# A change to a kernel

A Trainium2 kernel in Tile for eight cores. Each change is traced through the code before it is run; then its result is given, and at the end why.

## The inputs

From the reference program:

~~~python
D_MODEL = 1024
BATCH = 1
SEQ = 256
DEPTH = 2
CHUNK = 64
Q_BLOCK = 128
EPS = 1e-6
A_HEADS = 4
A_DK = 64
A_DV = 2 * A_DK
B_HEADS = 4
B_DH = 64
IDX_HEADS = 8
IDX_DIM = 32
DSA_TOPK_MAX = 256
C_HEADS = 4
C_Q_LORA = 256
C_KV_LORA = 128
C_NOPE = 32
C_ROPE = 16
C_DV = 64
ROPE_THETA = 10000.0
REL_BUCKETS = 32
REL_MAX_DIST = 128
N_GROUPS = 4
EXPERTS_PER_GROUP = 8
N_EXPERTS = N_GROUPS * EXPERTS_PER_GROUP
TOP_K_IN_GROUP = 2
D_EXPERT = 512
MOE_BLOCK = 256
IN_SPLITS = (A_HEADS * 2 * A_DK, A_HEADS * 2 * A_DK, A_HEADS * A_DV,
             B_HEADS * B_DH, B_HEADS * B_DH, B_HEADS * B_DH,
             IDX_HEADS * IDX_DIM, IDX_DIM, IDX_HEADS,
             C_Q_LORA, C_KV_LORA, C_ROPE)
D_IN = sum(IN_SPLITS)
D_MIX = A_HEADS * A_DV + B_HEADS * B_DH + C_HEADS * C_DV
kernel_name = "hymba_style_diff_dsa_mla_hiermoe"
_drawn_inputs = setup_float32
def setup_float32(seed: int = 0) -> dict:
    key = jax.random.key(0)
    ks = jax.random.split(key, 24)
    f32 = jnp.float32
    def nrm(k, shape, scale):
        return jax.random.normal(k, shape, f32) * scale
    def gain(k, shape):
        return 1.0 + 0.02 * jax.random.normal(k, shape, f32)
    return {
        "x": nrm(ks[0], (BATCH, SEQ, D_MODEL), 1.0),
        "w_in": nrm(ks[1], (DEPTH, D_MODEL, D_IN), D_MODEL ** -0.5),
        "w_out": nrm(ks[2], (DEPTH, D_MIX, D_MODEL), D_MIX ** -0.5),
        "norm_mix": gain(ks[3], (DEPTH, D_MODEL)),
        "norm_ffn": gain(ks[4], (DEPTH, D_MODEL)),
        "rel_bias": nrm(ks[5], (REL_BUCKETS, A_HEADS + B_HEADS), 0.5),
        "lam_q1": nrm(ks[6], (DEPTH, A_DK), 0.1),
        "lam_k1": nrm(ks[7], (DEPTH, A_DK), 0.1),
        "lam_q2": nrm(ks[8], (DEPTH, A_DK), 0.1),
        "lam_k2": nrm(ks[9], (DEPTH, A_DK), 0.1),
        "diff_subln": gain(ks[10], (DEPTH, A_DV)),
        "mla_q_norm": gain(ks[11], (DEPTH, C_Q_LORA)),
        "mla_kv_norm": gain(ks[12], (DEPTH, C_KV_LORA)),
        "w_uq": nrm(ks[13], (DEPTH, C_Q_LORA, C_HEADS * (C_NOPE + C_ROPE)), C_Q_LORA ** -0.5),
        "w_ukv": nrm(ks[14], (DEPTH, C_KV_LORA, C_HEADS * (C_NOPE + C_DV)), C_KV_LORA ** -0.5),
        "w_group": nrm(ks[15], (DEPTH, D_MODEL, N_GROUPS), D_MODEL ** -0.5),
        "b_group": nrm(ks[16], (DEPTH, N_GROUPS), 0.01),
        "w_expert": nrm(ks[17], (DEPTH, D_MODEL, N_EXPERTS), D_MODEL ** -0.5),
        "b_expert": nrm(ks[18], (DEPTH, N_EXPERTS), 0.01),
        "w_gate": nrm(ks[19], (DEPTH, N_EXPERTS, D_MODEL, D_EXPERT), D_MODEL ** -0.5),
        "w_up": nrm(ks[20], (DEPTH, N_EXPERTS, D_MODEL, D_EXPERT), D_MODEL ** -0.5),
        "w_down": nrm(ks[21], (DEPTH, N_EXPERTS, D_EXPERT, D_MODEL), D_EXPERT ** -0.5),
        "norm_final": gain(ks[22], (D_MODEL,)),
    }
def setup_float32(seed=0):
    import zlib
    import numpy as np
    out = dict(_drawn_inputs(seed))
    spreads = {}
    factors = {'mla_q_norm': 4.51,
     'mla_kv_norm': 3.78,
     'b_group': 4.081,
     'b_expert': 3.679,
     'norm_final': 8.009,
     'lam_q2': 4.663}
    for name, (base, spread) in spreads.items():
        noise = np.random.default_rng([zlib.crc32(name.encode()), seed]).standard_normal(out[name].shape)
        drawn = base * np.exp(spread * noise) if base else spread * noise
        out[name] = __import__('jax').numpy.asarray(drawn.astype(out[name].dtype))
    for name, factor in factors.items():
        out[name] = (out[name] * factor).astype(out[name].dtype)
    return out
def setup_inputs():
    return {k: jnp.asarray(v).astype(jnp.bfloat16) for k, v in setup_float32(0).items()}
~~~

## The kernel

This version passes the check below. Parts that the changes do not touch are left out, as marked.

~~~python
import math
import numpy as np
import ml_dtypes
from concourse import mybir
import concourse.bass as bass
import concourse.tile as tile
BF = mybir.dt.bfloat16
F32 = mybir.dt.float32
HF = mybir.dt.float16
I32 = mybir.dt.int32
Op = mybir.AluOpType
AF = mybir.ActivationFunctionType
AX = mybir.AxisListType
GROUPS = [list(range(8))]
NEG = -1.0e30
EPS = 1e-6
RING = 14
DEPTH_OUT = 3
def input_shard_spec():
    ax = ("core_a", "core_b", "hbm")
    return {
        "w_gate": (None, ax, None, None),
        "w_up": (None, ax, None, None),
        "w_down": (None, ax, None, None),
    }
def _bucket(rel):
    half, exact = 16, 8
    ret = np.where(rel > 0, half, 0)
    n = np.abs(rel)
    nf = np.maximum(n, 1).astype(np.float32)
    large = exact + (
        np.log(nf / np.float32(exact)).astype(np.float32) / np.float32(math.log(128 / exact)) * np.float32(half - exact)
    ).astype(np.int32)
    large = np.minimum(large, half - 1)
    return ret + np.where(n < exact, n, large)
def _consts():
    p = np.arange(128)
    c = {}
    c["ident"] = np.eye(128)
    c["flip"] = np.eye(128)[::-1]
    c["upper"] = (p[:, None] < p[None, :]).astype(np.float64)
    c["ones"] = np.ones((128, 128))
    r, t = p // 16, p % 16
    m = np.arange(32)
    c["sely"] = ((r[:, None] % 2 == m[None, :] // 16) & (t[:, None] == m[None, :] % 16)).astype(np.float64)
    c["selm"] = (t[:, None] == np.arange(16)[None, :]).astype(np.float64)
    c["iota1"] = np.broadcast_to(np.arange(1, 33), (128, 32))
    off, parts, pos = {}, [], 0
    for k, v in c.items():
        off[k] = (pos, v.shape[1])
        parts.append(v)
        pos += v.shape[1]
    packed = np.concatenate(parts, axis=1).astype(ml_dtypes.bfloat16)
    q = np.arange(256)
    mask = np.where((q[None, :] // 64) <= (q[:, None] // 64), 0.0, NEG).astype(ml_dtypes.bfloat16)
    ang = q[:, None].astype(np.float32) * (10000.0 ** (-np.arange(0, 16, 2, dtype=np.float32) / 16))[None, :]
    cos, sin = np.cos(ang), np.sin(ang)
    rope = np.concatenate([cos, cos, -sin, sin], axis=1).astype(np.float32)
    g = np.arange(128)
    tok = np.stack([32 * (g // 16) + 16 * h + g % 16 for h in range(2)])
    oh = np.zeros((2, 32, 512), dtype=ml_dtypes.bfloat16)
    for h in range(2):
        oh[h, _bucket(np.arange(512) - 255 - 16 * h), np.arange(512)] = 1.0
    return packed, off, oh, mask[tok[:, ::-1]], rope[tok], rope.reshape(2, 128, 32)
def kernel(tc, ins, outs):
    nc = tc.nc
    packed, coff, ohc, maskc, ropeqc, ropekc = _consts()
    dconst = nc.inline_tensor(packed, name="cpack")
    doh = nc.inline_tensor(ohc, name="coh")
    dmask = nc.inline_tensor(maskc, name="cmask")
    dropeq = nc.inline_tensor(ropeqc, name="cropeq")
    dropek = nc.inline_tensor(ropekc, name="cropek")
    emask_np = (np.arange(128)[:, None] // 32 == np.arange(4)[None, :]).astype(np.float32)
    pid = nc.sync.partition_id()
    half, hd = pid % 2, pid // 2
    vpid = nc.vector.partition_id()
    vhalf = vpid % 2
    import contextlib
    with contextlib.ExitStack() as st:
        cst = st.enter_context(tc.sbuf_pool(name="cst", bufs=1))
        wp = st.enter_context(tc.sbuf_pool(name="wp", bufs=1))
        ring = st.enter_context(tc.sbuf_pool(name="ring", bufs=RING))
        wk = st.enter_context(tc.sbuf_pool(name="wk", bufs=1))
        w2 = st.enter_context(tc.sbuf_pool(name="w2", bufs=1))
        psp = st.enter_context(tc.psum_pool(name="psp", bufs=8))
        dr = st.enter_context(tc.tile_pool(name="dr", bufs=1, space=bass.MemoryType.DRAM))
        def bank(shape=(128, 512), dt=F32):
            return psp.tile(list(shape), dt, name="bank", tag="bank")
        dep = mybir.DependencyInfo(mybir.DependencyClass.Sync, mybir.DependencyReason.DATA)
        chain = []
        def chained(out, in_):
            d = nc.sync.dma_start(out=out, in_=in_)
            if len(chain) >= DEPTH_OUT:
                tc.add_manual_dep(d.ins, chain[-DEPTH_OUT].ins.name, dep, reason="pace")
            chain.append(d)
        def plain(o, i):
            nc.sync.dma_start(out=o, in_=i)
        x = ins["x"]
        xt = wk.tile([128, 2, 1024], BF, name="xt", tag="bigx")
        for j in range(2):
            plain(xt[:, j, :], x[0][128 * j : 128 * j + 128, :])
        cb = cst.tile([128, packed.shape[1]], BF, name="cb")
        nc.scalar.dma_start(out=cb[:], in_=dconst[:, :])
        C = {k: cb[:, o : o + n] for k, (o, n) in coff.items()}
        ident = C["ident"]
        gmx = cst.tile([16, 128], BF, name="gmx")
        nc.scalar.dma_start(out=gmx[:], in_=ins["norm_mix"][:, :].flatten().rearrange("(r c) -> r c", c=128))
        mhalf = cst.tile([128, 4], F32, name="mhalf")
        nc.gpsimd.memset(mhalf[:], -0.5)
        warm = cst.tile([128, 1], F32, name="warm")
        nc.scalar.activation(warm[:], mhalf[:, 0:1], AF.Exp)
        wz, wqk, wob, wuq, wukv, wr_b = {}, {}, {}, {}, {}, {}
        def load_attn_weights(l, dma):
            wv = ins["w_in"][l].rearrange("(k p) f -> p k f", p=128)
            wz[l] = wp.tile([128, 8, 888], BF, name="wz", tag="wz")
            wqk[l] = wp.tile([128, 8, 384], BF, name="wqk", tag="wqk")
            dma(wz[l][:, :, 0:296], wv[:, :, 2304:2600])
            dma(wz[l][:, :, 296:696], wv[:, :, 2600:3000])
            dma(wz[l][:, :, 696:824], wv[:, :, bass.ds(hd * 128 + 1024, 128)])
            dma(wqk[l][:, :, 0:128], wv[:, :, bass.ds(hd * 128, 128)])
            dma(wqk[l][:, :, 128:256], wv[:, :, bass.ds(hd * 128 + 512, 128)])
            dma(wqk[l][:, :, 256:320], wv[:, :, bass.ds(hd * 64 + 1536, 64)])
            dma(wqk[l][:, :, 320:384], wv[:, :, bass.ds(hd * 64 + 1792, 64)])
            dma(wz[l][:, :, 824:888], wv[:, :, bass.ds(hd * 64 + 2048, 64)])
            wuq[l] = wp.tile([128, 2, 48], BF, name="wuq", tag="wuq")
            dma(wuq[l][:], ins["w_uq"][l].rearrange("(k p) f -> p k f", p=128)[:, :, bass.ds(hd * 48, 48)])
            wukv[l] = wp.tile([128, 96], BF, name="wukv", tag="wukv")
            dma(wukv[l][:], ins["w_ukv"][l][:, bass.ds(hd * 96, 96)])
        def load_out_weights(l, dma):
            wob[l] = wp.tile([128, 2, 1024], BF, name="wob", tag="wob")
            dma(wob[l][:, 0, :], ins["w_out"][l][bass.ds(hd * 128, 128), :])
            dma(wob[l][0:64, 1, :], ins["w_out"][l][bass.ds(hd * 64 + 512, 64), :])
            dma(wob[l][64:128, 1, :], ins["w_out"][l][bass.ds(hd * 64 + 768, 64), :])
            wr_b[l] = wp.tile([128, 8, 36], BF, name="wrb", tag="wrb")
            dma(wr_b[l][:, :, 0:4], ins["w_group"][l].rearrange("(k p) f -> p k f", p=128))
            dma(wr_b[l][:, :, 4:36], ins["w_expert"][l].rearrange("(k p) f -> p k f", p=128))
        load_attn_weights(0, plain)
        xo = wk.tile([32, 1024], BF, name="xo", tag="xrow")
        plain(xo[:], x[0][bass.ds(pid * 32, 32), :])
        oht = cst.tile([32, 512], BF, name="oht")
        plain(oht[:], doh[bass.ds(half, 1), :, :].rearrange("o p f -> (o p) f"))
        tab = cst.tile([32, 2], BF, name="tab")
        with nc.allow_non_contiguous_dma("tiny table columns"):
            plain(tab[:, 0:1], ins["rel_bias"][:, bass.ds(hd, 1)])
            plain(tab[:, 1:2], ins["rel_bias"][:, bass.ds(hd + 4, 1)])
        maskt = cst.tile([128, 256], BF, name="maskt")
        plain(maskt[:], dmask[bass.ds(half, 1), :, :].rearrange("o p f -> (o p) f"))
        gst = cst.tile([32, 128], BF, name="gst")
        def rows(name, r0, n):
            src = ins[name]
            flat = src[:, :].flatten() if len(src.shape) == 2 else src[:]
            plain(gst[r0 : r0 + n, :], flat.rearrange("(r c) -> r c", c=128))
        rows("mla_q_norm", 26, 4)
        rows("mla_kv_norm", 30, 2)
        rows("norm_ffn", 0, 16)
        rows("norm_final", 16, 8)
        rows("diff_subln", 24, 2)
        ropeq = cst.tile([128, 32], F32, name="ropeq")
        plain(ropeq[:], dropeq[bass.ds(half, 1), :, :].rearrange("o p f -> (o p) f"))
        ropek = cst.tile([128, 2, 32], F32, name="ropek")
        plain(ropek[:], dropek[:, :, :].rearrange("j p f -> p j f"))
        lamt = wk.tile([128, 4, 128], BF, name="lamt", tag="hh")
        for i, n in enumerate(("lam_q1", "lam_k1", "lam_q2", "lam_k2")):
            plain(lamt[:, i, :], ins[n][:, :].flatten().partition_broadcast(128))
        rbias = cst.tile([32, 2, 36], BF, name="rbias")
        for l in range(2):
            plain(rbias[:, l, 0:4], ins["b_group"][l].partition_broadcast(32))
            plain(rbias[:, l, 4:36], ins["b_expert"][l].partition_broadcast(32))
        identh = cst.tile([128, 128], HF, name="identh")
        nc.gpsimd.tensor_copy(identh[:], ident)
        gTm = cst.tile([128, 16], F32, name="gTm")
# ... lines 172 to 175 left out
        hT = wk.tile([128, 256, 8], HF, name="hT", tag="hT")
        junk = wk.tile([128, 2, 1024], BF, name="junk", tag="ypart")
        tps = []
        for j in range(2):
            ssx = wk.tile([128, 1], F32, name=f"ssx{j}")
# ... lines 181 to 184 left out
            rx = wk.tile([128, 1], F32, name=f"rx{j}")
            nc.gpsimd.tensor_scalar(rx[:], ssx[:], EPS, 0.0, Op.add, Op.add)
            rx2 = wk.tile([128, 1], F32, name=f"rx2{j}")
            nc.gpsimd.tensor_tensor(rx2[:], rx[:], mhalf[:, 0:1], Op.pow)
            dgx = wk.tile([128, 128], HF, name=f"dgx{j}")
            nc.vector.tensor_scalar(dgx[:], identh[:], rx2[:], 0.0, Op.mult, Op.add)
            for q4 in range(2):
                tp = bank((128, 4, 128))
                for k in range(4):
                    nc.tensor.matmul(tp[:, k, :], lhsT=xt[:, j, 512 * q4 + 128 * k : 512 * q4 + 128 * k + 128], rhs=dgx[:], start=True, stop=True)
                nd = 4 if q4 == 0 else 2
                ks = slice(4 * q4, 4 * q4 + nd)
                nc.vector.tensor_tensor(
                    hT[:, 128 * j : 128 * j + 128, ks].rearrange("p t k -> p k t"),
                    tp[:, 0:nd, :],
                    g_mix[0][:, ks].unsqueeze(2).to_broadcast([128, nd, 128]),
                    Op.mult,
                )
                for k in range(nd, 4):
                    kk = 4 * q4 + k
                    nc.scalar.activation(hT[:, 128 * j : 128 * j + 128, kk], tp[:, k, :], AF.Identity, scale=g_mix[0][:, kk : kk + 1])
        xT = wk.tile([128, 8, 32], F32, name="xT0")
        tpo = bank((128, 8, 32), BF)
        for k in range(8):
            nc.tensor.transpose(tpo[:, k, :], xo[:, 128 * k : 128 * k + 128], ident[0:32, 0:32])
        nc.scalar.copy(xT[:], tpo[:])
        gT = cst.tile([128, 32], F32, name="gT")
        gps = bank((128, 32), BF)
        nc.tensor.transpose(gps[:, :], gst[:, :], ident[0:32, 0:32])
        nc.vector.tensor_copy(gT[:], gps[:, :])
        g_ffn = [gT[:, 8 * l : 8 + 8 * l] for l in range(2)]
# ... lines 216 to 218 left out
        iota1f = cst.tile([128, 32], F32, name="iota1f")
        nc.gpsimd.tensor_copy(iota1f[:], C["iota1"])
        onesf = cst.tile([128, 128], F32, name="onesf")
        nc.gpsimd.memset(onesf[:], 1.0)
        iota32 = cst.tile([32, 32], F32, name="iota32")
        nc.gpsimd.tensor_scalar(iota32[:], C["iota1"][0:32, :], -1.0, 0.0, Op.add, Op.add)
        identf = cst.tile([128, 128], F32, name="identf")
        nc.gpsimd.tensor_copy(identf[:], ident)
        oneh = cst.tile([128, 1], HF, name="oneh")
        nc.gpsimd.memset(oneh[:], 1.0)
        lam_init = [0.8 - 0.6 * math.exp(-0.3 * l) for l in range(2)]
        nlam = cst.tile([128, 2], F32, name="nlam")
        g_sub = cst.tile([128, 2], F32, name="g_sub")
        lp = wk.tile([128, 2, 128], F32, name="lp", tag="xgf")
        ls = cst.tile([128, 2, 2], F32, name="ls")
        nc.gpsimd.tensor_tensor(lp[:, 0, :], lamt[:, 0, :], lamt[:, 1, :], Op.mult)
        nc.gpsimd.tensor_tensor(lp[:, 1, :], lamt[:, 2, :], lamt[:, 3, :], Op.mult)
        nc.vector.tensor_reduce(ls[:], lp[:].rearrange("p a (l d) -> p a l d", l=2), AX.X, Op.add)
        le = cst.tile([128, 2, 2], F32, name="le")
        nc.scalar.activation(le[:], ls[:], AF.Exp)
        ld = cst.tile([128, 2], F32, name="ld")
# ... lines 240 to 243 left out
        rbf = cst.tile([32, 2, 36], F32, name="rbf")
        nc.gpsimd.tensor_copy(rbf[:], rbias[:])
        qsc = 48.0 ** -0.5
        bp = bank((2, 512))
        nc.tensor.matmul(bp[:, :], lhsT=tab[:], rhs=oht[:], start=True, stop=True)
        bvt = cst.tile([2, 512], BF, name="bvt")
        nc.vector.tensor_copy(bvt[:], bp[:, :])
        scr = dr.tile([2, 512], BF, name="scr")
        nc.sync.dma_start(out=scr[:, :], in_=bvt[:])
        biasT = cst.tile([128, 2, 256], BF, name="biasT")
        for i in range(2):
            v = scr[i, 16:272]
            v = bass.AP(v.tensor, v.offset, [[32, 8], [1, 16], [1, 256]])
            nc.sync.dma_start(out=biasT[:, i, :], in_=v)
        biasA = cst.tile([128, 256], BF, name="biasA")
        nc.gpsimd.tensor_tensor(biasA[:], biasT[:, 0, :], maskt[:], Op.add)
        wexp = {}
        def load_expert(l, kind, e):
            t = ring.tile([128, 4096], BF, name="we", tag="we")
            wexp[(l, kind, e)] = t
            k = 4 if kind == "w_down" else 8
            src = ins[kind][l, e].rearrange("(k p) f -> p (k f)" if False else "(k p) f -> p k f", p=128)
            v = t[:].rearrange("p (k f) -> p k f", k=k)
            hk = k // 2
            chained(v[:, 0:hk, :], src[:, 0:hk, :])
            chained(v[:, hk:k, :], src[:, hk:k, :])
# ... lines 270 to 275 left out
        def softmax_rows(ps, pname):
            nm = w2.tile([128, 1], F32, name=pname + "nm")
            nc.vector.tensor_reduce(nm[:], ps, AX.X, Op.max, negate=True)
            pe = w2.tile([128, 256], HF, name=pname + "pe")
            sm = w2.tile([128, 1], F32, name=pname + "sm")
            nc.scalar.activation(pe[:], ps, AF.Exp, bias=nm[:], accum_out=sm[:])
            rs = w2.tile([128, 1], F32, name=pname + "rs")
            nc.vector.reciprocal(rs[:], sm[:])
            return pe, rs
        def transpose_p(src, name):
            tps = bank((128, 2, 128), HF)
            for j in range(2):
                nc.tensor.transpose(tps[:, j, :], src[:, 128 * j : 128 * j + 128], identh[:])
            o = w2.tile([128, 2, 128], HF, name=name)
            return tps, o
        def attention(l, hT):
            hk = [hT[:, :, k] for k in range(8)]
            hq = wk.tile([128, 8, 8, 16], HF, name="hq", tag="th")
            hv = hT[:].rearrange("p (r u) k -> p r u k", u=32)
            nc.vector.tensor_copy(hq[:, 0:4].rearrange("p k r t -> p r t k"), hv[:, :, bass.ds(vhalf * 16, 16), 0:4])
            nc.vector.tensor_copy(hq[:, 4:8].rearrange("p k r t -> p r t k"), hv[:, :, bass.ds(vhalf * 16, 16), 4:8])
            hql = [hq[:, k, :, :].rearrange("p r t -> p (r t)") for k in range(8)]
            wik4 = wk.tile([128, 8, 4, 32], BF, name="wik4", tag="xsel")
            nc.scalar.copy(wik4[:], wz[l][:, :, 256:288].unsqueeze(2).to_broadcast([128, 8, 4, 32]))
            wkr = wk.tile([128, 8, 16], BF, name="wkr", tag="wkr")
            nc.gpsimd.tensor_copy(wkr[:, :, 0:8], wz[l][:, :, 688:696])
            nc.gpsimd.tensor_copy(wkr[:, :, 8:16], wz[l][:, :, 680:688])
            wuqg = wk.tile([128, 2, 64], HF, name="wuqg", tag="wuqg")
# ... lines 304 to 307 left out
            wukvg = wk.tile([128, 96], HF, name="wukvg", tag="wukvg")
# ... lines 309 to 312 left out
            ikT = wk.tile([128, 256], HF, name="ikT", tag="ikT")
# ... lines 314 to 317 left out
            iw = wk.tile([128, 8], F32, name="iw", tag="iw")
# ... lines 319 to 323 left out
            iqT = wk.tile([128, 2, 128], HF, name="iqT", tag="iqT")
            nc.vector.tensor_copy(iqT[:], ps_iq[:])
            dg = wk.tile([128, 4, 128], HF, name="dg", tag="ysl")
            for i, h in enumerate((0, 4, 2, 6)):
                nc.gpsimd.tensor_scalar(dg[:, i, :], ident, iw[:, h : h + 1], 0.0, Op.mult, Op.add)
            rl = wk.tile([128, 4, 2, 256], HF, name="rl", tag="yq")
            for h in range(4):
                pd = bank((128, 2, 256))
                for tt in range(2):
                    nc.tensor.matmul(pd[:, tt, :], lhsT=iqT[32 * h : 32 * h + 32, tt, :], rhs=ikT[32 * h : 32 * h + 32, :], start=True, stop=True, tile_position=(32 * h, 0))
                if h % 2 == 0:
                    nc.scalar.activation(rl[:, h], pd[:], AF.Relu)
# ... lines 336 to 344 left out
            cT = wk.tile([128, 4, 128], HF, name="cT", tag="cT")
            nc.scalar.copy(cT[:].rearrange("p a b -> p (a b)"), ps_c[:, :])
            csq = wk.tile([128, 4, 128], HF, name="csq", tag="csq")
            nc.scalar.activation(csq[:, 0:2, :], ps_c[:, 0:256], AF.Square, scale=1.0 / 16.0)
            nc.scalar.activation(csq[:, 2:4, :], ps_c[:, 256:512], AF.Square, scale=128.0 ** -0.5)
            psc = bank((128, 256))
            nc.tensor.matmul(psc[:, :], lhsT=C["flip"], rhs=maskt[:], start=True, stop=False)
            n = 0
            for h in (1, 0, 3, 2):
                for tt in range(2):
                    lt = dg[:, h + tt, :] if h % 2 == 0 else identh[:]
                    n += 1
                    nc.tensor.matmul(psc[:, :], lhsT=lt, rhs=rl[:, h, tt, :], start=False, stop=n == 8)
            vv = wk.tile([128, 2, 192], HF, name="vv", tag="vv")
            pvs = []
            for j in range(2):
# ... lines 361 to 367 left out
                pvs.append(pv)
            pc = bank((128, 264))
            for f in range(2):
                nc.tensor.matmul(pc[:, 256:257], lhsT=csq[:, f, :], rhs=oneh[:, 0:1], start=f == 0, stop=f == 1)
            for j in range(2):
                nc.tensor.matmul(pc[:, 257 + j : 258 + j], lhsT=csq[:, 2 + j, :], rhs=oneh[:, 0:1], start=True, stop=True)
            for f in range(2):
                nc.tensor.matmul(pc[:, 0:64], lhsT=cT[:, f, :], rhs=wuqg[:, f, :], start=f == 0, stop=f == 1)
            for j in range(2):
                nc.tensor.matmul(pc[:, 64 + 96 * j : 160 + 96 * j], lhsT=cT[:, 2 + j, :], rhs=wukvg[:], start=True, stop=True)
            sc = [wk.tile([128, 256], F32, name=f"sc{i}", tag=f"sc{i}") for i in range(2)]
            m8 = wk.tile([128, 8, 8], F32, name="m8", tag="m8")
            state = [psc[:, :], 0]
            def rounds(n):
                for _ in range(n):
                    cur, r = state
                    nc.vector.max(m8[:, r, :], cur)
                    nc.vector.match_replace(sc[r % 2][:], m8[:, r, :], cur, -3.0e38)
                    state[0], state[1] = sc[r % 2][:], r + 1
            rounds(1)
            ce = wk.tile([128, 4], F32, name="ce", tag="ce")
            nc.vector.tensor_scalar(ce[:, 0:3], pc[:, 256:259], EPS, 0.0, Op.add, Op.add)
            cr = wk.tile([128, 4], F32, name="cr", tag="cr")
            nc.gpsimd.tensor_tensor(cr[:, 0:3], ce[:, 0:3], mhalf[:, 0:3], Op.pow)
            kq = wk.tile([128, 2, 48], HF, name="kq", tag="kq")
            rk = w2.tile([128, 2, 32], F32, name="rk")
            for j in range(2):
                nc.scalar.copy(vv[:, j, :], pvs[j][:, 16:208])
                nc.vector.tensor_tensor(rk[:, j, 0:16], pvs[j][:, 0:16], ropek[:, j, 0:16], Op.mult)
                nc.vector.tensor_tensor(rk[:, j, 16:32], pvs[j][:, 208:224], ropek[:, j, 16:32], Op.mult)
            nc.gpsimd.tensor_tensor(kq[:, :, 32:48], rk[:, :, 0:16], rk[:, :, 16:32], Op.add)
            ps_k = bank((128, 256))
            for k in range(8):
                nc.tensor.matmul(ps_k[:, :], lhsT=wqk[l][:, k, 128:256], rhs=hk[k], start=k == 0, stop=k == 7)
            kAT = wk.tile([128, 256], HF, name="kAT", tag="kAT")
# ... lines 403 to 406 left out
            qAT = wk.tile([128, 128], HF, name="qAT", tag="qAT")
            nc.scalar.activation(qAT[:], ps_q[:], AF.Identity, scale=0.125)
            plA = []
            for m in range(2):
                pl = bank((128, 256))
                nc.tensor.matmul(pl[:, :], lhsT=C["flip"], rhs=biasA[:], start=True, stop=False)
                nc.tensor.matmul(pl[:, :], lhsT=qAT[64 * m : 64 * m + 64, :], rhs=kAT[64 * m : 64 * m + 64, :], start=False, stop=True, tile_position=(64 * m, 0))
                plA.append(pl)
            rounds(1)
            qq = wk.tile([128, 48], HF, name="qq", tag="qq")
            vC = wk.tile([128, 2, 64], HF, name="vC", tag="vC")
            rq = w2.tile([128, 32], F32, name="rq")
            nc.vector.scalar_tensor_tensor(rq[:], pc[:, 32:64], cr[:, 0:1], ropeq[:], Op.mult, Op.mult)
            nc.scalar.activation(qq[:, 0:32], pc[:, 0:32], AF.Identity, scale=cr[:, 0:1])
            nc.gpsimd.tensor_tensor(qq[:, 32:48], rq[:, 0:16], rq[:, 16:32], Op.add)
            for j in range(2):
                nc.scalar.activation(kq[:, j, 0:32], pc[:, 64 + 96 * j : 96 + 96 * j], AF.Identity, scale=cr[:, 1 + j : 2 + j])
            tpk = bank((128, 3, 128), HF)
            for j in range(2):
                nc.tensor.transpose(tpk[0:48, 1 + j, :], kq[:, j, :], identh[:])
            nc.tensor.transpose(tpk[0:48, 0, :], qq[:], identh[:])
            qkT = wk.tile([48, 3, 128], HF, name="qkT", tag="qkT")
            nc.scalar.copy(qkT[:], tpk[0:48])
            rounds(1)
            nmA = [w2.tile([128, 1], F32, name=f"nmA{m}") for m in range(2)]
            peA = [w2.tile([128, 256], HF, name=f"peA{m}") for m in range(2)]
            smA = w2.tile([128, 2], F32, name="smA")
            for m in range(2):
                nc.vector.tensor_reduce(nmA[m][:], plA[m][:, :], AX.X, Op.max, negate=True)
                nc.scalar.activation(peA[m][:], plA[m][:, :], AF.Exp, bias=nmA[m][:], accum_out=smA[:, m : m + 1])
            for j in range(2):
                nc.scalar.activation(vC[:, j, :], pc[:, 96 + 96 * j : 160 + 96 * j], AF.Identity, scale=cr[:, 1 + j : 2 + j])
            plc = bank((128, 256))
            nc.tensor.matmul(plc[:, :], lhsT=C["flip"], rhs=maskt[:], start=True, stop=False)
            nc.tensor.matmul(plc[:, :], lhsT=qkT[:, 0, :], rhs=qkT[:, 1:3, :].rearrange("p a b -> p (a b)"), start=False, stop=True)
            ps_bk = bank((64, 256))
            for k in range(8):
# ... lines 444 to 448 left out
            rsA = w2.tile([128, 2], F32, name="rsA")
            nc.vector.reciprocal(rsA[:], smA[:])
            nmC = w2.tile([128, 1], F32, name="nmC")
            nc.vector.tensor_reduce(nmC[:], plc[:, :], AX.X, Op.max, negate=True)
            c1 = w2.tile([128, 1], F32, name="c1")
            nc.vector.tensor_tensor(c1[:], rsA[:, 1:2], nlam[:, l : l + 1], Op.mult)
            peC = w2.tile([128, 256], HF, name="peC")
            smC = w2.tile([128, 1], F32, name="smC")
            nc.scalar.activation(peC[:], plc[:, :], AF.Exp, bias=nmC[:], accum_out=smC[:])
            t1 = w2.tile([128, 256], HF, name="t1")
            nc.gpsimd.tensor_scalar(t1[:], peA[1][:], c1[:], 0.0, Op.mult, Op.add)
            kBT = wk.tile([64, 256], HF, name="kBT", tag="kBT")
            nc.scalar.copy(kBT[:], ps_bk[:])
            qBT = wk.tile([64, 128], HF, name="qBT", tag="qBT")
            nc.scalar.activation(qBT[:], ps_bq[:], AF.Identity, scale=0.125)
            rounds(1)
            aw = wk.tile([128, 256], HF, name="aw", tag="aw")
            nc.vector.scalar_tensor_tensor(aw[:], peA[0][:], rsA[:, 0:1], t1[:], Op.mult, Op.add)
            rsC = w2.tile([128, 1], F32, name="rsC")
            nc.vector.reciprocal(rsC[:], smC[:])
            pCn = wk.tile([128, 256], HF, name="pCn", tag="pCn")
# ... lines 470 to 475 left out
            an = w2.tile([128, 1], F32, name="an")
            jk3 = w2.tile([128, 128], HF, name="jk2")
            nc.scalar.activation(jk3[:], po[:], AF.Square, scale=128.0 ** -0.5, accum_out=an[:])
            an2 = w2.tile([128, 1], F32, name="an2")
            nc.gpsimd.tensor_scalar(an2[:], an[:], EPS, 0.0, Op.add, Op.add)
            an3 = w2.tile([128, 1], F32, name="an3")
# ... lines 482 to 487 left out
            plb = bank((128, 256))
            nc.tensor.matmul(plb[:, :], lhsT=C["flip"], rhs=biasT[:, 1, :], start=True, stop=False)
            nc.tensor.matmul(plb[:, :], lhsT=qBT[:], rhs=kBT[:], start=False, stop=False)
            oA = wk.tile([128, 128], HF, name="oA", tag="oA")
            nc.scalar.activation(oA[:], po[:], AF.Identity, scale=an3[:])
            mixA = wk.tile([128, 128], HF, name="mixA", tag="mixA")
# ... lines 494 to 496 left out
            mixB = wk.tile([128, 128], HF, name="mixB", tag="mixB")
            nc.scalar.copy(mixB[64:128, :], pbc[64:128, :])
            rounds(3)
            selb = wk.tile([128, 256], BF, name="selb", tag="selb")
            nc.vector.tensor_scalar(selb[:], state[0], -2.0e38, NEG, Op.is_gt, Op.mult)
            nc.tensor.matmul(plb[:, :], lhsT=ident, rhs=selb[:], start=False, stop=True)
            pB, rB = softmax_rows(plb[:, :], "B")
            pBn = wk.tile([128, 256], HF, name="pBn", tag="pBn")
            nc.vector.tensor_scalar(pBn[:], pB[:], rB[:], 0.0, Op.mult, Op.add)
            pys = [bank() for _ in range(2)]
            for f in range(2):
                nc.tensor.matmul(pys[f][:, :], lhsT=mixA[:], rhs=wob[l][:, 0, 512 * f : 512 * f + 512], start=True, stop=False)
            tps, bTT = transpose_p(pBn[:], "pBT")
            nc.vector.tensor_copy(bTT[:, 0, :], tps[:, 0, :])
# ... lines 511 to 514 left out
            yp = wk.tile([128, 1024], HF, name="yp", tag="t2")
            for f in range(2):
                nc.tensor.matmul(pys[f][:, :], lhsT=mixB[:], rhs=wob[l][:, 1, 512 * f : 512 * f + 512], start=False, stop=True)
                (nc.scalar.copy if f == 0 else nc.vector.tensor_copy)(yp[:, 512 * f : 512 * f + 512], pys[f][:, :])
            yr = wk.tile([128, 1024], HF, name="yr", tag="yr")
            with tc.collective(replica_groups=GROUPS, shared_outs=[yr[:]], sems=1) as cc:
                (rv,) = cc.sems
                inc = cc.remote_dma_broadcast_einops(yr[:], yp[:], remote_sem=rv, rearrange="R (S t) f -> S (R t) f")
                cc.wait_inc(rv, inc, acquire=[yr[:]])
            return yr
        def moe(l, yr, xT):
            wrf = wk.tile([128, 8, 36], F32, name="wrf", tag="wrf")
            nc.gpsimd.tensor_copy(wrf[:], wr_b[l][:])
            px = bank((128, 8, 32))
            for k in range(8):
                nc.tensor.matmul(px[:, k, :], lhsT=yr[:, 128 * k : 128 * k + 128], rhs=C["sely"], start=True, stop=True)
            x2 = wk.tile([128, 8, 32], F32, name=f"x2_{l}")
            nc.vector.tensor_tensor(x2[:], px[:], xT[:], Op.add)
            xg = wk.tile([128, 8, 32], F32, name="xgf", tag="xgf")
            nc.vector.tensor_tensor(xg[:], x2[:], g_ffn[l].unsqueeze(2).to_broadcast([128, 8, 32]), Op.mult)
            xgb = wk.tile([128, 8, 32], BF, name="xgb", tag="xgb")
            nc.scalar.copy(xgb[:], xg[:])
            sq = wk.tile([128, 8, 32], BF, name="sq", tag="sq")
# ... lines 538 to 541 left out
            xrow = wk.tile([32, 1024], BF, name="xrow", tag="xrow")
            nc.vector.tensor_copy(xrow[:, 0:512], prow[:, 0:512])
            nc.scalar.copy(xrow[:, 512:1024], prow[:, 512:1024])
            xa = wk.tile([128, 2, 1024], BF, name="xa", tag="bigx")
            with tc.collective(replica_groups=GROUPS, shared_outs=[xa[:]], sems=1) as cc:
                (rv,) = cc.sems
                inc = cc.remote_dma_broadcast_einops(xa[:], xrow[:], remote_sem=rv, repeat="R (h t) f -> S (R t) h f", sizes={"h": 2})
# ... lines 549 to 552 left out
            G = wk.tile([32, 33], F32, name="G", tag="G")
            ms = w2.tile([32, 1], F32, name="ms")
# ... lines 555 to 559 left out
            lg = wk.tile([32, 48], F32, name="lg", tag="lg")
            nc.gpsimd.memset(lg[:, 36:40], -3.0e38)
            nc.vector.scalar_tensor_tensor(lg[:, 0:36], pr2[:, 0:36], G[:, 32:33], rbf[:, l, :], Op.mult, Op.add)
            gl8 = wk.tile([32, 8], F32, name="gl8", tag="gl8")
            nc.gpsimd.memset(gl8[:, 4:8], -3.0e38)
            nc.vector.tensor_copy(gl8[:, 0:4], lg[:, 0:4])
            gm = wk.tile([32, 8], F32, name="gm", tag="gm")
            gi = wk.tile([32, 8], mybir.dt.uint32, name="gi", tag="gi")
            nc.vector.max(gm[:], gl8[:])
            nc.vector.max_index(gi[:], gm[:], gl8[:])
            gne = wk.tile([32, 4], F32, name="gne", tag="gne")
            nc.vector.tensor_tensor(gne[:], gi[:, 0:1].to_broadcast([32, 4]), iota32[:, 0:4], Op.not_equal)
            ngm = wk.tile([32, 1], F32, name="ngm", tag="ngm")
            nc.vector.tensor_scalar(ngm[:], gm[:, 0:1], -1.0, 0.0, Op.mult, Op.add)
            ge = wk.tile([32, 4], F32, name="ge", tag="ge")
            gs = wk.tile([32, 1], F32, name="gs", tag="gs")
            nc.scalar.activation(ge[:], lg[:, 0:4], AF.Exp, bias=ngm[:], accum_out=gs[:])
            el = wk.tile([32, 4, 8], F32, name="el", tag="el")
            nc.vector.scalar_tensor_tensor(el[:], gne[:].unsqueeze(2).to_broadcast([32, 4, 8]), -1.0e30, lg[:, 4:36].rearrange("p (g e) -> p g e", g=4), Op.mult, Op.add)
            em = wk.tile([32, 8], F32, name="em", tag="em")
            ei = wk.tile([32, 8], mybir.dt.uint32, name="ei", tag="ei")
            elf = el[:].rearrange("p g e -> p (g e)")
            nc.vector.max(em[:], elf)
            e2 = wk.tile([32, 1], F32, name="e2", tag="e2")
            nc.scalar.activation(e2[:], em[:, 0:1], AF.Exp, bias=em[:, 1:2], scale=-1.0)
            nc.vector.max_index(ei[:], em[:], elf)
            o1 = wk.tile([32, 32], F32, name="o1", tag="o1")
            nc.vector.tensor_tensor(o1[:], ei[:, 0:1].to_broadcast([32, 32]), iota32[:], Op.is_equal)
            o2 = wk.tile([32, 32], F32, name="o2", tag="o2")
            nc.vector.tensor_tensor(o2[:], ei[:, 1:2].to_broadcast([32, 32]), iota32[:], Op.is_equal)
            dn = wk.tile([32, 1], F32, name="dn", tag="dn")
            nc.vector.scalar_tensor_tensor(dn[:], e2[:], 1.0, gs[:], Op.add, Op.mult)
            o3 = wk.tile([32, 32], F32, name="o3", tag="o3")
            nc.vector.scalar_tensor_tensor(o3[:], o2[:], e2[:], o1[:], Op.mult, Op.add)
            g1 = wk.tile([32, 1], F32, name="g1", tag="g1")
            nc.vector.reciprocal(g1[:], dn[:])
            nc.vector.tensor_scalar(G[:, 0:32], o3[:], g1[:], 0.0, Op.mult, Op.add)
            GA = wk.tile([128, 2, 33], F32, name="GA", tag="GA")
            with tc.collective(replica_groups=GROUPS, shared_outs=[GA[:]], sems=1) as cc:
                (rv,) = cc.sems
                inc = cc.remote_dma_broadcast_einops(GA[:], G[:], remote_sem=rv, repeat="R (h t) f -> S (R t) h f", sizes={"h": 2})
                cc.wait_inc(rv, inc, acquire=[GA[:]])
            mk = wk.tile([128, 2, 4], BF, name="mk", tag="mk")
            nc.vector.tensor_scalar(mk[:], GA[:, :, bass.ds(vpid * 4, 4)], 0.0, 0.0, Op.is_gt, Op.add)
            gmy = wk.tile([128, 2, 4], F32, name="gmy", tag="gmy")
            nc.vector.tensor_copy(gmy[:], GA[:, :, bass.ds(vpid * 4, 4)])
            rhl = wk.tile([128, 2, 2], BF, name="rhl", tag="rhl")
            nc.vector.tensor_copy(rhl[:, :, 0:1], GA[:, :, 32:33])
            nc.vector.tensor_tensor(rhl[:, :, 1:2], GA[:, :, 32:33], rhl[:, :, 0:1], Op.subtract)
            prk = bank((128, 16))
            nc.tensor.matmul(prk[:, 0:4], lhsT=C["upper"], rhs=mk[:, 0, :], start=True, stop=True)
            nc.tensor.matmul(prk[:, 4:8], lhsT=C["ones"], rhs=mk[:, 0, :], start=True, stop=False)
            nc.tensor.matmul(prk[:, 4:8], lhsT=C["upper"], rhs=mk[:, 1, :], start=False, stop=True)
            nc.tensor.matmul(prk[:, 8:12], lhsT=C["ones"], rhs=mk[:, 0, :], start=True, stop=False)
            nc.tensor.matmul(prk[:, 8:12], lhsT=C["ones"], rhs=mk[:, 1, :], start=False, stop=True)
            rm = wk.tile([128, 8], F32, name="rm", tag="rm")
            nc.vector.scalar_tensor_tensor(rm[:], prk[:, 0:8], 1.0, mk[:].rearrange("p j e -> p (j e)"), Op.add, Op.mult)
            cmax = wk.tile([128, 1], I32, name="cmax", tag="cmax")
            nc.vector.tensor_reduce(cmax[:], prk[:, 8:12], AX.X, Op.max)
            ypart = wk.tile([128, 2, 1024], BF, name="ypart", tag="ypart")
            def moe_round(first):
                D = wk.tile([128, 8, 32], BF, name="D", tag="D")
                nc.vector.tensor_tensor(D[:], iota1f[:].unsqueeze(1).to_broadcast([128, 8, 32]), rm[:].unsqueeze(2).to_broadcast([128, 8, 32]), Op.is_equal)
                Dv = D[:].rearrange("p (j e) s -> p j (e s)", j=2)
                DG = wk.tile([128, 8, 32], BF, name="DG", tag="DG")
                nc.vector.tensor_tensor(DG[:], D[:], gmy[:].rearrange("p j e -> p (j e)").unsqueeze(2).to_broadcast([128, 8, 32]), Op.mult)
                DGv = DG[:].rearrange("p (j e) s -> p j (e s)", j=2)
                xs = [bank((128, 4, 128)) for _ in range(2)]
# ... lines 628 to 630 left out
                xsel = wk.tile([128, 8, 128], BF, name="xsel", tag="xsel")
# ... lines 632 to 636 left out
                rs = wk.tile([128, 1], F32, name="rslot", tag="rslot")
                nc.vector.tensor_reduce(rs[:], prs[:, :], AX.X, Op.add)
                rsh = wk.tile([128, 1], F32, name="rsh", tag="rsh")
                nc.vector.tensor_scalar(rsh[:], rs[:], 0.5, 0.0, Op.mult, Op.add)
                rs2 = wk.tile([128, 1], F32, name="rs2", tag="rs2")
# ... lines 642 to 645 left out
                DT = wk.tile([128, 2, 128], BF, name="DT", tag="DT")
# ... lines 647 to 652 left out
                th = wk.tile([128, 512], F32, name="th", tag="th")
                nc.scalar.activation(th[:], pg[:, :], AF.Tanh, scale=rsh[:])
                t2 = wk.tile([128, 512], F32, name="t2", tag="t2")
                nc.vector.scalar_tensor_tensor(t2[:], th[:], 1.0, pg[:, :], Op.add, Op.mult)
                hh = wk.tile([128, 512], BF, name="hh", tag="hh")
# ... lines 658 to 661 left out
                hTm = wk.tile([128, 4, 128], BF, name="hTm", tag="hTm")
                nc.vector.tensor_copy(hTm[:, 0:2, :], thp[:, 0:2, :])
                nc.scalar.copy(hTm[:, 2:4, :], thp[:, 2:4, :])
                ysl = wk.tile([128, 1024], BF, name="ysl", tag="ysl")
# ... lines 666 to 686 left out
            yq = wk.tile([128, 2, 1024], BF, name="yq", tag="yq")
# ... lines 688 to 695 left out
            x3 = wk.tile([128, 8, 32], F32, name=f"x3_{l}")
            nc.vector.tensor_tensor(x3[:], px[:], x2[:], Op.add)
            return x3
        def rstd_rows(xv):
            sq = wk.tile([128, 8, 32], BF, name="sq3", tag="sq")
            nc.scalar.activation(sq[:], xv[:], AF.Square)
            pr = bank((32, 4))
            for k in range(8):
                nc.tensor.matmul(pr[:, 0:1], lhsT=sq[:, k, :], rhs=C["ones"][:, 0:1], start=k == 0, stop=k == 7)
            ms = w2.tile([32, 1], F32, name="ms")
            nc.vector.tensor_scalar(ms[:], pr[:, 0:1], 1.0 / 1024.0, EPS, Op.mult, Op.add)
            r = w2.tile([32, 1], F32, name="rr")
            nc.gpsimd.tensor_tensor(r[:], ms[:], mhalf[0:32, 0:1], Op.pow)
            return r
# ... lines 710 to 718 left out
        dgr = wk.tile([32, 32], F32, name="dgr")
# ... lines 720 to 722 left out
        xg = wk.tile([128, 8, 32], F32, name="xgf", tag="xgf")
        nc.vector.tensor_tensor(xg[:], x3[:], g_mix[1].unsqueeze(2).to_broadcast([128, 8, 32]), Op.mult)
        ho = wk.tile([128, 32, 8], HF, name="ho")
        nc.vector.tensor_tensor(ho[:].rearrange("p t k -> p k t"), xg[:], pbr[:, :].unsqueeze(1).to_broadcast([128, 8, 32]), Op.mult)
        hT1 = wk.tile([128, 256, 8], HF, name="hT1", tag="hT")
# ... lines 728 to 734 left out
        xg = wk.tile([128, 8, 32], F32, name="xgf", tag="xgf")
        nc.vector.tensor_tensor(xg[:], x5[:], g_fin.unsqueeze(2).to_broadcast([128, 8, 32]), Op.mult)
        r = rstd_rows(x5)
        orow = wk.tile([32, 1024], BF, name="orow")
# ... lines 739 to 746 left out
        oa = wk.tile([128, 2, 1024], BF, name="oa", tag="bigx")
# ... lines 748 to 756 left out
~~~

## The check

Each version is built for the chip and then run in the instruction-level simulator with its race detector on. The run must end, and the outputs must be finite and agree with the reference within bounds. A version can fail by a data race, a semaphore race, a deadlock, NaN or inf, wrong values, a read of memory that it has not written, or a refusal by the build. The simulator fills memory that was never written with NaN and refuses most reads of bytes that still belong to an earlier tile. Tile gives a tile its slot at its first write; tiles of one tag take their slots in the order in which the code first writes them, while other ready work may be reordered; a deadlock over slots is found when the kernel is built. The race detector takes semaphore waits and drains, with what follows from them, as order. Queue order serves between TensorE's matmuls and transposes, except in the row-tile case below; on another engine it does not order a compute instruction's write after an earlier compute instruction's read, whatever the distance. It also counts as data races, when nothing orders them, two engines on one PSUM bank and 32-partition quadrant, reads included; two matmuls from different row tiles of one tiling mode into one bank and quadrant; and two Pool instructions in which different Q7 cores both read or both write the same 16 partitions, the cores being counted from each operand's start partition. A wait on an engine's compute instruction covers its earlier compute instructions. Most reads of SBUF or PSUM bytes last written under another tensor's name are refused, padding included.

## Change 1, to the kernel above

~~~diff
--- before.py
+++ after.py
@@ -50,7 +50,6 @@
         off[k] = (pos, v.shape[1])
         parts.append(v)
         pos += v.shape[1]
-    packed = np.concatenate(parts, axis=1).astype(ml_dtypes.bfloat16)
     q = np.arange(256)
     mask = np.where((q[None, :] // 64) <= (q[:, None] // 64), 0.0, NEG).astype(ml_dtypes.bfloat16)
     ang = q[:, None].astype(np.float32) * (10000.0 ** (-np.arange(0, 16, 2, dtype=np.float32) / 16))[None, :]
@@ -58,19 +57,20 @@
     rope = np.concatenate([cos, cos, -sin, sin], axis=1).astype(np.float32)
     g = np.arange(128)
     tok = np.stack([32 * (g // 16) + 16 * h + g % 16 for h in range(2)])
-    oh = np.zeros((2, 32, 512), dtype=ml_dtypes.bfloat16)
+    hc = np.zeros((2, 128, 832), dtype=ml_dtypes.bfloat16)
+    hc[:, :, 0:256] = mask[tok[:, ::-1]]
+    hc[:, :, 256:320] = np.ascontiguousarray(rope[tok]).view(ml_dtypes.bfloat16)
     for h in range(2):
-        oh[h, _bucket(np.arange(512) - 255 - 16 * h), np.arange(512)] = 1.0
-    return packed, off, oh, mask[tok[:, ::-1]], rope[tok], rope.reshape(2, 128, 32)
+        hc[h, _bucket(np.arange(512) - 255 - 16 * h), 320 + np.arange(512)] = 1.0
+    ropek = np.ascontiguousarray(rope.reshape(2, 128, 32).transpose(1, 0, 2)).reshape(128, 64)
+    off["ropek"] = (pos, 128)
+    parts = [v.astype(ml_dtypes.bfloat16) for v in parts] + [ropek.view(ml_dtypes.bfloat16)]
+    return np.concatenate(parts, axis=1), off, hc
 def kernel(tc, ins, outs):
     nc = tc.nc
-    packed, coff, ohc, maskc, ropeqc, ropekc = _consts()
+    packed, coff, hconst = _consts()
     dconst = nc.inline_tensor(packed, name="cpack")
-    doh = nc.inline_tensor(ohc, name="coh")
-    dmask = nc.inline_tensor(maskc, name="cmask")
-    dropeq = nc.inline_tensor(ropeqc, name="cropeq")
-    dropek = nc.inline_tensor(ropekc, name="cropek")
-    emask_np = (np.arange(128)[:, None] // 32 == np.arange(4)[None, :]).astype(np.float32)
+    dhalf = nc.inline_tensor(hconst, name="chalf")
     pid = nc.sync.partition_id()
     half, hd = pid % 2, pid // 2
     vpid = nc.vector.partition_id()
@@ -103,6 +103,7 @@
         nc.scalar.dma_start(out=cb[:], in_=dconst[:, :])
         C = {k: cb[:, o : o + n] for k, (o, n) in coff.items()}
         ident = C["ident"]
+        ropek = C["ropek"].bitcast(F32).rearrange("p (j f) -> p j f", j=2)
         gmx = cst.tile([16, 128], BF, name="gmx")
         nc.scalar.dma_start(out=gmx[:], in_=ins["norm_mix"][:, :].flatten().rearrange("(r c) -> r c", c=128))
         mhalf = cst.tile([128, 4], F32, name="mhalf")
@@ -135,37 +136,33 @@
             dma(wr_b[l][:, :, 0:4], ins["w_group"][l].rearrange("(k p) f -> p k f", p=128))
             dma(wr_b[l][:, :, 4:36], ins["w_expert"][l].rearrange("(k p) f -> p k f", p=128))
         load_attn_weights(0, plain)
+        tab = cst.tile([32, 2], BF, name="tab")
+        with nc.allow_non_contiguous_dma("tiny table columns"):
+            plain(tab[:].unsqueeze(2), ins["rel_bias"][:, :].rearrange("b (g h) -> b g h", g=2)[:, :, bass.ds(hd, 1)])
+        hc = cst.tile([128, 832], BF, name="hc")
+        plain(hc[:], dhalf[bass.ds(half, 1), :, :].rearrange("o p f -> (o p) f"))
+        maskt = hc[:, 0:256]
+        ropeq = hc[:, 256:320].bitcast(F32)
+        oht = hc[0:32, 320:832]
         xo = wk.tile([32, 1024], BF, name="xo", tag="xrow")
         plain(xo[:], x[0][bass.ds(pid * 32, 32), :])
-        oht = cst.tile([32, 512], BF, name="oht")
-        plain(oht[:], doh[bass.ds(half, 1), :, :].rearrange("o p f -> (o p) f"))
-        tab = cst.tile([32, 2], BF, name="tab")
-        with nc.allow_non_contiguous_dma("tiny table columns"):
-            plain(tab[:, 0:1], ins["rel_bias"][:, bass.ds(hd, 1)])
-            plain(tab[:, 1:2], ins["rel_bias"][:, bass.ds(hd + 4, 1)])
-        maskt = cst.tile([128, 256], BF, name="maskt")
-        plain(maskt[:], dmask[bass.ds(half, 1), :, :].rearrange("o p f -> (o p) f"))
         gst = cst.tile([32, 128], BF, name="gst")
+        lamt = wk.tile([128, 4, 128], BF, name="lamt", tag="hh")
+        rbias = cst.tile([32, 2, 36], BF, name="rbias")
         def rows(name, r0, n):
             src = ins[name]
             flat = src[:, :].flatten() if len(src.shape) == 2 else src[:]
-            plain(gst[r0 : r0 + n, :], flat.rearrange("(r c) -> r c", c=128))
-        rows("mla_q_norm", 26, 4)
-        rows("mla_kv_norm", 30, 2)
-        rows("norm_ffn", 0, 16)
-        rows("norm_final", 16, 8)
-        rows("diff_subln", 24, 2)
-        ropeq = cst.tile([128, 32], F32, name="ropeq")
-        plain(ropeq[:], dropeq[bass.ds(half, 1), :, :].rearrange("o p f -> (o p) f"))
-        ropek = cst.tile([128, 2, 32], F32, name="ropek")
-        plain(ropek[:], dropek[:, :, :].rearrange("j p f -> p j f"))
-        lamt = wk.tile([128, 4, 128], BF, name="lamt", tag="hh")
-        for i, n in enumerate(("lam_q1", "lam_k1", "lam_q2", "lam_k2")):
-            plain(lamt[:, i, :], ins[n][:, :].flatten().partition_broadcast(128))
-        rbias = cst.tile([32, 2, 36], BF, name="rbias")
-        for l in range(2):
-            plain(rbias[:, l, 0:4], ins["b_group"][l].partition_broadcast(32))
-            plain(rbias[:, l, 4:36], ins["b_expert"][l].partition_broadcast(32))
+            nc.gpsimd.dma_start(out=gst[r0 : r0 + n, :], in_=flat.rearrange("(r c) -> r c", c=128))
+        def small_loads():
+            rows("mla_q_norm", 26, 4)
+            rows("mla_kv_norm", 30, 2)
+            rows("norm_ffn", 0, 16)
+            rows("norm_final", 16, 8)
+            rows("diff_subln", 24, 2)
+            for i, n in enumerate(("lam_q1", "lam_k1", "lam_q2", "lam_k2")):
+                nc.gpsimd.dma_start(out=lamt[:, i, :], in_=ins[n][:, :].flatten().partition_broadcast(128))
+            nc.gpsimd.dma_start(out=rbias[:, :, 0:4], in_=ins["b_group"][:, :].partition_broadcast(32))
+            nc.gpsimd.dma_start(out=rbias[:, :, 4:36], in_=ins["b_expert"][:, :].partition_broadcast(32))
         identh = cst.tile([128, 128], HF, name="identh")
         nc.gpsimd.tensor_copy(identh[:], ident)
         gTm = cst.tile([128, 16], F32, name="gTm")
@@ -203,6 +200,7 @@
                 for k in range(nd, 4):
                     kk = 4 * q4 + k
                     nc.scalar.activation(hT[:, 128 * j : 128 * j + 128, kk], tp[:, k, :], AF.Identity, scale=g_mix[0][:, kk : kk + 1])
+        small_loads()
         xT = wk.tile([128, 8, 32], F32, name="xT0")
         tpo = bank((128, 8, 32), BF)
         for k in range(8):
@@ -245,7 +243,7 @@
         nc.gpsimd.tensor_copy(rbf[:], rbias[:])
         qsc = 48.0 ** -0.5
         bp = bank((2, 512))
-        nc.tensor.matmul(bp[:, :], lhsT=tab[:], rhs=oht[:], start=True, stop=True)
+        nc.tensor.matmul(bp[:, :], lhsT=tab[:], rhs=oht, start=True, stop=True)
         bvt = cst.tile([2, 512], BF, name="bvt")
         nc.vector.tensor_copy(bvt[:], bp[:, :])
         scr = dr.tile([2, 512], BF, name="scr")
@@ -256,7 +254,7 @@
             v = bass.AP(v.tensor, v.offset, [[32, 8], [1, 16], [1, 256]])
             nc.sync.dma_start(out=biasT[:, i, :], in_=v)
         biasA = cst.tile([128, 256], BF, name="biasA")
-        nc.gpsimd.tensor_tensor(biasA[:], biasT[:, 0, :], maskt[:], Op.add)
+        nc.gpsimd.tensor_tensor(biasA[:], biasT[:, 0, :], maskt, Op.add)
         wexp = {}
         def load_expert(l, kind, e):
             t = ring.tile([128, 4096], BF, name="we", tag="we")
@@ -348,7 +346,7 @@
             nc.scalar.activation(csq[:, 0:2, :], ps_c[:, 0:256], AF.Square, scale=1.0 / 16.0)
             nc.scalar.activation(csq[:, 2:4, :], ps_c[:, 256:512], AF.Square, scale=128.0 ** -0.5)
             psc = bank((128, 256))
-            nc.tensor.matmul(psc[:, :], lhsT=C["flip"], rhs=maskt[:], start=True, stop=False)
+            nc.tensor.matmul(psc[:, :], lhsT=C["flip"], rhs=maskt, start=True, stop=False)
             n = 0
             for h in (1, 0, 3, 2):
                 for tt in range(2):
@@ -416,7 +414,7 @@
             qq = wk.tile([128, 48], HF, name="qq", tag="qq")
             vC = wk.tile([128, 2, 64], HF, name="vC", tag="vC")
             rq = w2.tile([128, 32], F32, name="rq")
-            nc.vector.scalar_tensor_tensor(rq[:], pc[:, 32:64], cr[:, 0:1], ropeq[:], Op.mult, Op.mult)
+            nc.vector.scalar_tensor_tensor(rq[:], pc[:, 32:64], cr[:, 0:1], ropeq, Op.mult, Op.mult)
             nc.scalar.activation(qq[:, 0:32], pc[:, 0:32], AF.Identity, scale=cr[:, 0:1])
             nc.gpsimd.tensor_tensor(qq[:, 32:48], rq[:, 0:16], rq[:, 16:32], Op.add)
             for j in range(2):
@@ -437,7 +435,7 @@
             for j in range(2):
                 nc.scalar.activation(vC[:, j, :], pc[:, 96 + 96 * j : 160 + 96 * j], AF.Identity, scale=cr[:, 1 + j : 2 + j])
             plc = bank((128, 256))
-            nc.tensor.matmul(plc[:, :], lhsT=C["flip"], rhs=maskt[:], start=True, stop=False)
+            nc.tensor.matmul(plc[:, :], lhsT=C["flip"], rhs=maskt, start=True, stop=False)
             nc.tensor.matmul(plc[:, :], lhsT=qkT[:, 0, :], rhs=qkT[:, 1:3, :].rearrange("p a b -> p (a b)"), start=False, stop=True)
             ps_bk = bank((64, 256))
             for k in range(8):
~~~

### Trace

1. Hunks in order.
 - `_consts`: `packed` is built later, with `ropek` appended as raw bf16 halves under `off["ropek"] = (pos, 128)`. A new `hc` of shape (2, 128, 832) replaces the one-hot, the mask and ropeq.
 - `kernel`: two inline tensors, `cpack` and `chalf`, instead of five; `emask_np` is gone.
 - `ropek` becomes a bitcast view of `cb`.
 - The `tab` load becomes one DMA. Tile `hc` is added in `cst`, with views `maskt`, `ropeq`, `oht`. The `gst`, `lamt` and `rbias` loads move into `small_loads` on `nc.gpsimd`, with `rbias` in two DMAs instead of four.
 - `small_loads()` is called after the hT loop.
 - `oht`, `maskt` and `ropeq` lose `[:]` at six uses.

2. Packing of `cb`. Widths are ident 128, flip 128, upper 128, ones 128, sely 32, selm 16, iota1 32, so `pos` = 592. The appended part is (128, 64) f32 viewed as (128, 128) bf16. The earlier parts are cast to bf16 first, so the concatenation has one dtype and copies bits. Columns 592..719 hold ropek; the total is 720. The offsets of older keys are unchanged.

3. Does `ropek` keep its values? The old DMA gave `ropek[p, j, f] = rope[128j + p, f]`. The new array is `rope.reshape(2,128,32).transpose(1,0,2)`, flattened per p as (j f). The view `.bitcast(F32).rearrange("p (j f) -> p j f", j=2)` gives [128, 2, 32] with the same element at each index. The start is byte 1184, a multiple of 4, and the row is 1440 bytes, also a multiple of 4. The reads `ropek[:, j, 0:16]` and `ropek[:, j, 16:32]` fall within it. The Trainium skill requires an operand to start at a multiple of its element size, which holds.

4. Values in `chalf`. Columns 0..255 take `mask[tok[:, ::-1]]`, shape (2, 128, 256), as before. Columns 256..319 take `rope[tok]`, (2, 128, 32) f32 viewed as (2, 128, 64) bf16; both sides are bf16, so bits are copied. Columns 320..831 take the one-hot, with row `_bucket(...)` in 0..31: for column 0 and h = 0, rel = -255 gives bucket 15, row 15; for column 511, rel = 256 gives row 31. Rows 32..127 are zero from `np.zeros` and are not read by `oht = hc[0:32, 320:832]`.

5. Who writes the bytes of `maskt`, `ropeq` and `oht` before they are read? `plain(hc[:], dhalf[bass.ds(half, 1), :, :]...)` writes all 128 × 832 under the name hc, and the views slice hc. `ropeq` starts at byte 512 of a 1664-byte row, f32 aligned, and is [128, 32]. All readers come later in program order: the `bp` matmul, `biasA`, `psc`, `plc` and `rq`. In `bp`, lhsT `tab` is [32, 2] at partition 0 and rhs `oht` is [32, 512] at partition 0, so contraction 32 and one bank of 512 f32 agree. `rq` has one PSUM tensor, one SBUF tensor and one pointer scalar, as legal as before.

6. Do raw halves of f32 values cause NaN? Some low 16-bit halves of cos and sin will have all eight exponent bits set and look like bf16 NaN or inf. They are touched as bf16 only by the two DMAs, which have equal dtypes on both sides and so move bytes. No compute line reads columns 592..719 of `cb` or 256..319 of `hc` as bf16: every other use goes through its own `C[...]` slice, `maskt` or `oht`. Arithmetic sees them only through the F32 views. Whether a checker inspects moved data per element is not stated; nothing printed makes it so. This stays as a residual risk.

7. `tab`. The destination `tab[:].unsqueeze(2)` is [32, 2, 1]. The source [32, 8] is viewed as [32, 2, 4] and sliced with `bass.ds(hd, 1)` to [32, 2, 1]. Group 0 gives column hd and group 1 gives 4 + hd: for hd = 3, columns 3 and 7, equal to the old pair. It lies inside `allow_non_contiguous_dma`.

8. The `gst` rows: 26..29, 30..31, 0..15, 16..23, 24..25. Together they are 0..31 with no hole or overlap. The printed reader is `nc.tensor.transpose(gps[:, :], gst[:, :], ...)`, after the `small_loads()` call. Could a reader precede it? Between the definition and the call stand `identh`, `gTm`, lines 172 to 175 and 181 to 184 left out, and the hT loop. The printed tile for `norm_mix` is `gmx`, loaded on the scalar queue, which fits `gTm` with 16 columns; the hidden lines cannot be inspected. The `lamt` readers (`lp`) and the `rbias` reader (`rbf`) come after the call.

9. `rbias`. The source `ins["b_group"][:, :].partition_broadcast(32)` has shape [32, 2, 4] against `rbias[:, :, 0:4]`; `b_expert` gives [32, 2, 32] against columns 4..35. All 36 columns are filled for both layers. The source repeats elements and the destination does not, which the DMA rules allow.

10. Is the Pool queue a legal issuer? The transfers are plain copies with equal dtypes, no transpose; the Trainium skill allows plain copies from GpSimd as software-generated descriptors. Eleven DMAs are added: five, four and two. The largest, `lamt[:, i, :]`, has 128 rows of 256 bytes, so descriptor counts are small. Readers on Pool (`lp`, `rbf`) and on TensorE (`gst`) need completion waits. The framework generates these from tile accesses, and no manual semaphore was removed with the old DMAs.

11. Can moving the first write of `lamt` make a slot cycle? Its tag "hh" in `wk` has one slot, shared with `hh` in the partly left out `moe_round`. `lamt` is first written at `small_loads()`, still before any `hh`, and its last printed readers are the two `lp` products, which depend on nothing from the expert layers. `gst` and `rbias` have their own tags in `cst`. `xo` keeps tag "xrow" ahead of `xrow`. The code writes the eleven DMAs after the printed `rx` and `rx2` work, which does not depend on them. No cycle forms.

12. Does the view of `maskt` on Pool create a core mismatch? `biasA`, `biasT[:, 0, :]` and `maskt` all start at partition 0 with 128 partitions, so core k stays on its own 16. The bytes of `hc` are written only once, so there is no later write for a reader to race with.

13. Space. Removed: oht 1024, maskt 512, ropeq 128, ropek 256 = 1920 bytes per partition. Added: hc 1664 plus 256 in `cb` = 1920. The net change is zero.

14. Names. `emask_np` has no printed use; hidden lines are not guessed at. `doh`, `dmask`, `dropeq` and `dropek` were used only in removed loads among the printed lines. All printed `maskt`, `oht` and `ropeq` uses are plain views now, and `ropek[:, j, ...]` indexes a view as `C["ones"][:, 0:1]` already does.

15. Weighing. No printed line gives a wrong element, an unwritten byte or an unordered access. The riskiest new access is the f32 bitcast inside bf16 tiles, closed by byte offsets 1184 and 512 and the full-width writes of `cb` and `hc`; NaN-looking halves in the DMAs and the two-dimensional `partition_broadcast` remain small doubts. A pass is the forecast.

Verdict before the run: it passes the check (chance of passing: 79 in 100).

### Result

The version produced NaN or inf.

~~~text
concourse.bass_interp.WorkerFailure: Worker process crashed during simulation: 1 (exit code 1), 2 (exit code 1), 3 (exit code 1), 4 (exit code 1), 5 (exit code 1), 6 (exit code 1), 7 (exit code 1), 8 (exit code 1)
Worker 1 raised bass_rust.NonfiniteError: cpack has 72 nan elements, 0.078125%
(The other workers' errors are in this exception's `raised`, and on stderr.)
~~~

## Trying a fix

Step 6 names this risk. The message's 72 NaN elements at 0.078125% are of 128 × 720 bf16 elements, all of `cpack`; only the appended `ropek` halves can be NaN. `chalf` carries `rope[tok]` the same way. Both need a finite dtype for loading.

~~~diff
--- before.py
+++ after.py
@@ -66,5 +66,6 @@
     off["ropek"] = (pos, 128)
     parts = [v.astype(ml_dtypes.bfloat16) for v in parts] + [ropek.view(ml_dtypes.bfloat16)]
-    return np.concatenate(parts, axis=1), off, hc
+    packed = np.ascontiguousarray(np.concatenate(parts, axis=1)).view(np.float32)
+    return packed, off, hc.view(np.float32)
 def kernel(tc, ins, outs):
     nc = tc.nc
@@ -100,6 +101,6 @@
         for j in range(2):
             plain(xt[:, j, :], x[0][128 * j : 128 * j + 128, :])
-        cb = cst.tile([128, packed.shape[1]], BF, name="cb")
-        nc.scalar.dma_start(out=cb[:], in_=dconst[:, :])
+        cb = cst.tile([128, 2 * packed.shape[1]], BF, name="cb")
+        nc.scalar.dma_start(out=cb[:].bitcast(F32), in_=dconst[:, :])
         C = {k: cb[:, o : o + n] for k, (o, n) in coff.items()}
         ident = C["ident"]
@@ -141,5 +142,5 @@
             plain(tab[:].unsqueeze(2), ins["rel_bias"][:, :].rearrange("b (g h) -> b g h", g=2)[:, :, bass.ds(hd, 1)])
         hc = cst.tile([128, 832], BF, name="hc")
-        plain(hc[:], dhalf[bass.ds(half, 1), :, :].rearrange("o p f -> (o p) f"))
+        plain(hc[:].bitcast(F32), dhalf[bass.ds(half, 1), :, :].rearrange("o p f -> (o p) f"))
         maskt = hc[:, 0:256]
         ropeq = hc[:, 256:320].bitcast(F32)
~~~

As F32, the rope values are whole again, and each pair of finite bf16 constants has a finite upper half, so neither tensor holds NaN. Boundaries 592, 256 and 320 are even, so no pair is mixed. Bytes, tile sizes and views stay the same. The remaining risks are subnormal pairs changed by a copy, a check that scans whole bf16 tiles, and a fault in the moved loads that this stop hid. A pass is likely. Chance of passing: 84 in 100.

The patched version passed the check.

The run confirms that both constant tensors pass when declared and loaded as F32, even with `cb` and `hc` still bf16 tiles; it was not run on a chip. The bytes in those tiles and the arithmetic are as before, so the patch only quiets the check. It gives up no part of the change. Its `chalf` half was not tested alone, so that half's need is not proven.

## Why change 1 failed

The rule comes from the message and the passing run: constants are tested for non-finite elements under the dtype in which they are declared and loaded, whatever view computes on them later. The runs do not separate declaration from load. Before the change, `dropeq` and `dropek` were float32 tensors loaded into F32 tiles, so no half was ever an element.

On a chip only the checker objects: these are same-dtype DMA copies, which the Trainium skill describes as memcpy by default, and compute reads the rope bytes only as F32.

The trace in hindsight. Step 6 went wrong. It described the bit patterns that "look like bf16 NaN or inf", then discounted them with "nothing printed makes it so". It gave most weight to what arithmetic reads. The check lists "NaN or inf" among the failures and does not limit it to computed values, and `nc.scalar.dma_start(out=cb[:], in_=dconst[:, :])` moved the constants as bf16.

The printed code gave the scale: 128 × 64 = 8192 f32 values, hence 8192 low halves. If their bits were evenly spread, about one in 256 would have all eight exponent bits set, roughly 32, so at least one NaN was to be expected.

Step 15 then named the f32 bitcast as the riskiest access and closed it by byte offsets 1184 and 512. Those offsets are right but answer alignment, not the dtype of the load. The patched version keeps both offsets. Step 1 miscounts: the diff drops `[:]` at five uses, not six (`oht` once, `maskt` three times, `ropeq` once), which has no bearing on the failure.

To carry over. When a change packs f32 constants into a tensor declared and loaded as bf16, test the raw halves as bf16 values, since this simulator refused NaN there even though compute reads only an F32 view. Declaring and loading the packed tensor as f32, with its finite bf16 part read as bf16, avoided it here.
